# A change to a kernel

A Trainium2 kernel in Tile. Each change is traced through the code before it is run; then its result is given, and at the end why.

## The inputs

From the reference program:

~~~python
D_MODEL = 1024
BATCH = 1
SEQ = 2048
DEPTH = 1
CHUNK = 64
D_MIX = D_MODEL
LRU_WIDTH = D_MIX // 2
LRU_HEADS = 8
LRU_HEAD_DIM = LRU_WIDTH // LRU_HEADS
CONV_WIDTH = 4
LRU_C = 8.0
POOL_WIDTH = D_MIX - LRU_WIDTH
POOL_WINDOWS = (2, 4, 8, 16)
POOL_GROUPS = len(POOL_WINDOWS)
POOL_GROUP_DIM = POOL_WIDTH // POOL_GROUPS
D_IN = 2 * LRU_WIDTH + POOL_WIDTH
D_FF = ((8 * D_MODEL // 3 + 255) // 256) * 256
EPS = 1e-6
kernel_name = "hybrid_rglru_multiscale_pool_swiglu"
_first_inputs = setup_inputs
_narrow_inputs = setup_inputs
~~~

The reference program's inputs, by name, type and shape:

~~~text
x: float32 [1, 2048, 1024]
norm_mix_g: float32 [1, 1024]
w_in: float32 [1, 1024, 1536]
conv_w: float32 [1, 4, 512]
conv_b: float32 [1, 512]
gate_a_w: float32 [1, 8, 64, 64]
gate_a_b: float32 [1, 512]
gate_x_w: float32 [1, 8, 64, 64]
gate_x_b: float32 [1, 512]
lru_lambda: float32 [1, 512]
pool_w: float32 [1, 4, 128, 128]
pool_b: float32 [1, 512]
pool_scale: float32 [1, 512]
norm_lru_g: float32 [1, 512]
norm_pool_g: float32 [1, 512]
w_out: float32 [1, 1024, 1024]
norm_ffn_g: float32 [1, 1024]
ffn_w1: float32 [1, 1024, 2816]
ffn_w3: float32 [1, 1024, 2816]
ffn_w2: float32 [1, 2816, 1024]
final_norm_g: float32 [1024]
~~~

## The kernel

This version passes the check below.

~~~python
from contextlib import ExitStack
import numpy as np
import concourse.bass as bass
import concourse.tile as tile
from concourse import mybir
from concourse._compat import with_exitstack
F32 = mybir.dt.float32
F32R = mybir.dt.float32r
I32 = mybir.dt.int32
AF = mybir.ActivationFunctionType
ALU = mybir.AluOpType
PSUM = bass.MemoryType.PSUM
DRAM = bass.MemoryType.DRAM
P = 128
S = 2048
D = 1024
KC = D // P
W = 512
NB = W // P
NF = 22
T = 512
NCH = S // T
NH = 2
NP = NF // 2
WINDOWS = (2, 4, 8, 16)
EPS = 1e-6
N_BIG = {"x": 4, "r": 2, "m": 6, "o": 5}
N_T2 = {"up": 4, "tm": 2, "e": 2, "nr": 2, "r1": 1, "sx": 2, "sm": 3, "so": 3, "s": 4, "f": 5}
N_WSP, N_RAW = 4, 6
AHEAD = 400
FIRST = 1500
WARM = 9
GATES = 0
RSQRT_MAGIC = 1597463007.0
ON = {
    "w": "VP",
    "xc": "VPPV",
    "decay": "VAVA",
    "input": "PVPV",
    "gate": "PVVP",
    "norm": "VPVV",
    "sq_lru": "VPVV", "sq_pool": "PPVV", "sq_h1": "PVPPPVPP",
}
LAST = (
    (1, 0, T, "PPVPVPVV", (0, 1, 2, 3, 4, 6)),
    (0, 0, T // 2, "PPPPPPVV", (2, 5)),
    (0, T // 2, T, "PVVVVVVV", (2, 5)),
)
NOT_LAST = tuple((t, 0, T, "PPPPPPPP", (0, 2, 3, 5, 6)) for t in (1, 0))
SUM_AT = {("u", 1): (0, 7, 0), ("u", 2): (1, 8, 6), ("u", 3): (2, 9, 6), ("o", 1): (3, 7, 4)}
ORDER = "x1 m0 u1 x2 o0 x3 m1 u2 m2 u3 m3 o1 o2 H o3"
VEC = {}
_n = 0
for _name, _cols in (("g_mix", 8), ("conv_w", 16), ("conv_b", 4), ("ba", 4), ("bx", 4),
                     ("lam", 4), ("pool_b", 4), ("pool_s", 4), ("g_y", 8),
                     ("g_ffn", 8), ("g_out", 8)):
    VEC[_name] = (_n, _cols)
    _n += _cols
NV = _n
@with_exitstack
def trunk(ctx: ExitStack, tc: tile.TileContext, xT, w_io, w13, w2, gates, pool_w, w_inT, vecs,
          consts, outT):
    nc = tc.nc
    const = ctx.enter_context(tc.tile_pool(name="const", bufs=1))
    dram = ctx.enter_context(tc.tile_pool(name="dram", bufs=1, space=DRAM))
    vec = const.tile([P, NV], F32, name="vec")
    nc.sync.dma_start(vec, vecs)
    cst = const.tile([P, P + 16], F32, name="cst")
    ident = cst[:, 0:P]
    invc = cst[:, P:P + 16]
    ones = const.tile([P, 1], F32, name="ones")
    nc.vector.memset(ones, 1.0)
    warm = const.tile([P, 1], F32, name="warm")
    nc.scalar.activation(warm, ones, AF.Copy)
    def v(name, i=None):
        a, n = VEC[name]
        return vec[:, a:a + n] if i is None else vec[:, a + i:a + i + 1]
    hb = const.tile([P, 8], F32, name="hb")
    nc.vector.tensor_scalar(hb[:, 0:4], v("ba"), 0.5, None, ALU.mult)
    nc.vector.tensor_scalar(hb[:, 4:8], v("bx"), 0.5, None, ALU.mult)
    bs = const.tile([P, 4], F32, name="bs")
    nc.vector.tensor_tensor(bs, v("pool_b"), v("pool_s"), ALU.mult)
    def softplus_neg(lam):
        n = [0]
        def t(dt=F32):
            n[0] += 1
            return const.tile([P, 4], dt, name=f"sp{n[0]}", tag="sp", bufs=8)
        def ts(in0, s1, s2, o0, o1=None, dt=F32):
            o = t(dt)
            if o1 is None:
                nc.vector.tensor_scalar(o, in0, s1, None, o0)
            else:
                nc.vector.tensor_scalar(o, in0, s1, s2, o0, o1)
            return o
        def stt(in0, s, in1, o0, o1):
            o = t()
            nc.vector.scalar_tensor_tensor(o, in0, s, in1, o0, o1)
            return o
        neg = ts(lam, -1.0, None, ALU.mult)
        ab = t()
        nc.vector.tensor_tensor(ab, lam, neg, ALU.max)
        y = ts(ab, 80.0, -1.0, ALU.min, ALU.mult)
        magic = 12582912.0 + 127.0
        zn = ts(y, 1.4426950408889634, magic, ALU.mult, ALU.add)
        nf = ts(zn, magic, None, ALU.subtract)
        f = stt(nf, -0.693359375, y, ALU.mult, ALU.add)
        f = stt(nf, 2.12194440e-4, f, ALU.mult, ALU.add)
        coef = [1.0 / 5040, 1.0 / 720, 1.0 / 120, 1.0 / 24, 1.0 / 6, 0.5, 1.0, 1.0]
        p = ts(f, coef[0], coef[1], ALU.mult, ALU.add)
        for c in coef[2:]:
            q = t()
            nc.vector.tensor_tensor(q, p, f, ALU.mult)
            p = ts(q, c, None, ALU.add)
        pw = t(I32)
        nc.vector.tensor_scalar(pw, zn.bitcast(I32), 23, None, ALU.logical_shift_left)
        z = t()
        nc.vector.tensor_tensor(z, p, pw.bitcast(F32), ALU.mult)
        den = ts(z, 2.0, None, ALU.add)
        rec = t()
        nc.vector.reciprocal(rec, den)
        q = t()
        nc.vector.tensor_tensor(q, z, rec, ALU.mult)
        q2 = t()
        nc.vector.tensor_tensor(q2, q, q, ALU.mult)
        ks = [1.0 / k for k in (17, 15, 13, 11, 9, 7, 5, 3, 1)]
        p = ts(q2, ks[0], ks[1], ALU.mult, ALU.add)
        for c in ks[2:]:
            m = t()
            nc.vector.tensor_tensor(m, p, q2, ALU.mult)
            p = ts(m, c, None, ALU.add)
        l1p = stt(p, 2.0, q, ALU.mult, ALU.mult)
        return stt(neg, 0.0, l1p, ALU.max, ALU.add)
    h1_d = dram.tile([NCH, 2, P, NB, T], F32, name="h1_d")
    wp_d = dram.tile([NB, P, KC, P], F32, name="wp_d")
    h2_d = dram.tile([NCH, 2, P, NB, T], F32, name="h2_d")
    cio_d = dram.tile([20, 2, P, 2, W], F32, name="cio_d")
    c13_d = dram.tile([NP, 2, 7, P, 2, W], F32, name="c13_d")
    c2_d = dram.tile([NP, 7, P, 2, W], F32, name="c2_d")
    pool = ctx.enter_context(tc.tile_pool(name="pool", bufs=1))
    psum = ctx.enter_context(tc.tile_pool(name="psum", bufs=1, space=PSUM))
    def big(name, tag, dt=F32):
        return pool.tile([P, NB, T], dt, name=name, tag="big_" + tag, bufs=N_BIG[tag])
    def t2(name, tag, shape=(P, T), dt=F32):
        return pool.tile(list(shape), dt, name=name, tag="t2_" + tag, bufs=N_T2[tag])
    def wsp(name, shape):
        return pool.tile(list(shape), F32R, name=name, tag="wsp", bufs=N_WSP)
    n_kept = [0]
    def kept(cache):
        n_kept[0] += 1
        if n_kept[0] % 7 in (1, 3, 5):
            parts = []
            for i in range(2):
                t = pool.tile([P, W], F32, name="w_kept", tag="raw", bufs=N_RAW)
                nc.sync.dma_start(t, cache[:, i])
                parts.append(t.bitcast(F32R))
            return parts
        t = pool.tile([P, 2, W], F32, name="w_kept2", tag="wsp", bufs=N_WSP)
        nc.sync.dma_start(t, cache)
        t = t.bitcast(F32R)
        return t[:, 0], t[:, 1]
    def split_kept(src, cache, prepare=AHEAD, eng=None):
        w_ = wsp("w_hl", (P, 2, W))
        with tc.high_priority(prepare):
            split(w_[:, 0], w_[:, 1], src, eng)
        nc.sync.dma_start(cache, w_.bitcast(F32))
        return w_[:, 0], w_[:, 1]
    def load_raw(src, shape):
        raw = pool.tile(list(shape), F32, name="raw", tag="raw", bufs=N_RAW)
        nc.sync.dma_start(raw, src)
        return raw
    def bank(name):
        return psum.tile([P, T], F32, name=name, tag="mm", bufs=4)
    def bank_x(name, tag):
        return psum.tile([P, T], F32, name=name, tag="ps_" + tag, bufs=2)
    def small(name, n, dt=F32, **kw):
        return pool.tile([P, n], dt, name=name, **{"bufs": 2, **kw})
    def eng(what, i):
        return {"V": nc.vector, "P": nc.gpsimd}[ON[what][i % len(ON[what])]]
    def copy_a(out, in_):
        return nc.scalar.activation(out, in_, AF.Copy)
    def issue_after(later, earlier):
        tc.add_manual_dep(later.ins, earlier.ins.name, mybir.DependencyInfo(
            mybir.DependencyClass.NoSync, mybir.DependencyReason.DATA), reason="issue order")
    def split(hi, lo, src, eng=None):
        copy_a(hi, src)
        (eng or nc.vector).tensor_tensor(lo, src, hi.bitcast(F32), ALU.subtract)
    def mm3(ps, wh, wl, xh, xl, first, last, **kw):
        i = nc.tensor.matmul(ps, wh, xh, start=first, stop=False, **kw)
        nc.tensor.matmul(ps, wh, xl, start=False, stop=False, **kw)
        nc.tensor.matmul(ps, wl, xh, start=False, stop=last, **kw)
        return i
    last_nr = {}
    def norm_factor(ssq, width, tag="nr", ahead=0):
        with tc.high_priority(ahead):
            return spread(norm_root(ssq, width), tag)
    def norm_root(ssq, width):
        nt = ssq.shape[1] // P
        cols = bank_x("cols", "n")
        for t in range(nt):
            last_nr["sum"] = nc.tensor.matmul(cols[:, t:t + 1], ssq[:, t * P:(t + 1) * P], ones,
                                            start=(t == 0), stop=(t == nt - 1), skip_group_check=True)
            if t == 0:
                last_nr["first"] = last_nr["sum"]
        m = small("nr_m", nt, tag="nr_s", bufs=8)
        nc.vector.tensor_scalar(m, cols[:, 0:nt], 1.0 / width, EPS, ALU.mult, ALU.add)
        yi = small("nr_i", nt, I32, tag="nr_s", bufs=8)
        nc.vector.tensor_scalar(yi, m.bitcast(I32), -0.5, RSQRT_MAGIC, ALU.mult, ALU.add)
        y = yi.bitcast(F32)
        for k in range(3):
            a = small(f"nr_a{k}", nt, tag="nr_s", bufs=8)
            nc.vector.scalar_tensor_tensor(a, y, -0.5, y, ALU.mult, ALU.mult)
            b = small(f"nr_b{k}", nt, tag="nr_s", bufs=8)
            nc.vector.tensor_tensor(b, a, m, ALU.mult)
            y2 = small(f"nr_y{k}", nt, tag="nr_s", bufs=8)
            last_nr["root"] = nc.vector.scalar_tensor_tensor(y2, b, 1.5, y, ALU.add, ALU.mult)
            y = y2
        return y
    def spread(y, tag="nr"):
        nt = y.shape[1]
        bc = bank_x("bc", "n")
        for t in range(nt):
            last_nr["spread"] = nc.tensor.matmul(
                bc[:, t * P:(t + 1) * P], y[:, t:t + 1].broadcast_to([P, P]), ident,
                start=(t == 0), stop=(t == nt - 1), skip_group_check=True)
        r = t2("r", tag)[:, 0:nt * P]
        copy_a(r, bc[:, 0:nt * P])
        return r
    def add_sq(total, y, tag, eng):
        sq = t2("sq", tag)[:, 0:y.shape[1]]
        nc.scalar.activation(sq, y, AF.Square)
        if total is None:
            return sq
        eng.tensor_tensor(total, total, sq, ALU.add)
        return total
    gw = []
    def gate_weights():
        for i in range(2):
            raw = load_raw(gates[:, i * T:(i + 1) * T], (P, T))
            gw.append((t2("g_hi", "s", dt=F32R), t2("g_lo", "s", dt=F32R)))
            split(*gw[i], raw)
    def fold_pool(gi):
        maps = load_raw(pool_w, (P, NB, P))
        for h in range(2):
            wt = load_raw(w_inT[gi, :, NB * h:NB * (h + 1)], (P, NB, P))
            ps = bank_x("ps_w", "g")
            for k in range(NB):
                nc.tensor.matmul(ps[:, k * P:(k + 1) * P], wt[:, k], maps[:, gi],
                                 start=(k == 0), stop=(k == NB - 1), skip_group_check=True)
            w = t2("w_pool", "f", (P, NB, P))
            copy_a(w, ps.rearrange("p (k m) -> p k m", k=NB))
            nc.sync.dma_start(wp_d[gi, :, NB * h:NB * (h + 1)], w)
    state = {}
    lru_sum = {}
    def x_stage(c):
        parts, raws = [], []
        for h in range(2):
            x = big("x_raw", "r")
            if c == 0:
                for k in range(NB):
                    nc.scalar.dma_start(x[:, k], xT[c, h, :, k])
                if h == 0:
                    w0.extend(first_weights())
                    nc.sync.dma_start(cst, consts)
            else:
                nc.sync.dma_start(x, xT[c, h])
            raws.append(x)
        for h, x in enumerate(raws):
            xh, xl = big("x_hi", "x", F32R), big("x_lo", "x", F32R)
            for k in range(NB):
                g = v("g_mix", NB * h + k)
                with tc.high_priority(0 if c else AHEAD):
                    nc.scalar.activation(xh[:, k], x[:, k], AF.Copy, scale=g)
                    nc.vector.scalar_tensor_tensor(xl[:, k], x[:, k], g, xh[:, k].bitcast(F32),
                                                   ALU.mult, ALU.subtract)
            parts.append((xh, xl))
        total = None
        for h, x in enumerate(raws):
            for k in range(NB):
                with tc.high_priority(0 if c else FIRST):
                    total = add_sq(total, x[:, k], "sx" if c or total is None else ("sm", "so")[k % 2],
                                   nc.gpsimd if c else nc.vector)
        return norm_factor(total, D, "r1", 0 if c else FIRST), parts
    split_before = set()
    def weights(blk):
        if blk in split_before:
            return [kept(cio_d[blk, h]) for h in range(2)]
        split_before.add(blk)
        src = wp_d[blk - 8] if 8 <= blk < 12 else w_io[blk if blk < 8 else blk - 4]
        raw = [load_raw(src[:, NB * h:NB * (h + 1)], (P, NB, P)) for h in range(2)]
        return [split_kept(raw[h].rearrange("p k m -> p (k m)"), cio_d[blk, h], FIRST, eng("w", blk))
                for h in range(2)]
    unstored = []
    def first_weights():
        raw = {(h, b): load_raw(w_io[b, :, NB * h:NB * (h + 1)], (P, NB, P)) for h in range(2) for b in range(2)}
        ws = [[], []]
        for (h, b), r in raw.items():
            w_ = wsp("w_hl", (P, 2, W))
            with tc.high_priority(FIRST):
                split(w_[:, 0], w_[:, 1], r.rearrange("p k m -> p (k m)"))
            unstored.append((cio_d[b, h], w_))
            ws[b].append((w_[:, 0], w_[:, 1]))
        split_before.update((0, 1))
        return ws
    def project(blk0, nblk, parts, evacuate, at=None, first=False, stage=None):
        for i in range(nblk):
            if first and i == 3:
                gate_weights()
            if first and i == 7:
                for gi in range(NB):
                    fold_pool(gi)
            if first and i < 2:
                if i == 0:
                    side = [bank("ps"), bank("ps")]
                    for k in range(KC):
                        xh, xl = parts[k // NB]
                        col = slice(k % NB * P, k % NB * P + P)
                        for ps, ws in zip(side, w0):
                            wh, wl = ws[k // NB]
                            mm3(ps, wh[:, col], wl[:, col], xh[:, k % NB], xl[:, k % NB], k == 0, k == KC - 1)
                        if k % NB == NB - 1:
                            for _ in range(2):
                                cache, w_ = unstored.pop(0)
                                nc.sync.dma_start(cache, w_.bitcast(F32))
                with tc.high_priority(AHEAD):
                    evacuate(i, side[i])
                continue
            ws = weights(blk0 + i)
            ps = bank("ps")
            for k in range(KC):
                xh, xl = parts[k // NB]
                wh, wl = ws[k // NB]
                col = slice(k % NB * P, k % NB * P + P)
                i_ = mm3(ps, wh[:, col], wl[:, col], xh[:, k % NB], xl[:, k % NB], k == 0, k == KC - 1)
                if (i, k) == at:
                    issue_after(i_, last_nr["spread"])
                if SUM_AT.get(stage, (0,))[1:] == (i, k):
                    issue_after(lru_sum[SUM_AT[stage][0]], i_)
            with tc.high_priority(AHEAD):
                evacuate(i, ps)
    def u_stage(c, r1, parts):
        ul = big("u_l", "m")
        ug = big("u_g", "m")
        up = []
        def evacuate(blk, ps):
            if blk < 4:
                nc.vector.tensor_tensor(ul[:, blk], ps, r1, ALU.mult)
            elif blk < 8:
                nc.vector.tensor_tensor(ug[:, blk - 4], ps, r1, ALU.mult)
            else:
                gi = blk - 8
                u = t2(f"u_p{gi}", "up", (P, 16 + T))
                if c == 0:
                    nc.vector.memset(u[:, 0:16], 0.0)
                else:
                    nc.vector.tensor_copy(u[:, 0:16], state["halo_p", gi])
                nc.vector.tensor_tensor(u[:, 16:], ps, r1, ALU.mult)
                hl = small(f"hal_p{gi}", 16)
                nc.vector.tensor_copy(hl, u[:, T:T + 16])
                state["halo_p", gi] = hl
                up.append(u)
        project(0, 12, parts, evacuate, None if c else (3, 5), c == 0, ("u", c))
        return ul, ug, up
    def mixers(c, ul, ug, up):
        xc, t0, t1 = big("xc", "r" if c == NCH - 1 else "m"), big("t0", "m"), big("t1", "m")
        halo = state.get("halo_l")
        for b in range(NB):
            x, u = xc[:, b], ul[:, b]
            def tap(k):
                return v("conv_w", 4 * k + b)
            nc.vector.tensor_scalar(x, u, tap(3), v("conv_b", b), ALU.mult, ALU.add)
            for d in range(1, 4):
                nc.vector.scalar_tensor_tensor(x[:, d:], u[:, 0:T - d], tap(3 - d), x[:, d:],
                                               ALU.mult, ALU.add)
                if halo is not None:
                    nc.vector.scalar_tensor_tensor(x[:, 0:d], halo[:, 3 * b + 3 - d:3 * b + 3],
                                                   tap(3 - d), x[:, 0:d], ALU.mult, ALU.add)
            for gate, t in ((0, t0), (1, t1)):
                if gate == 0:
                    xh, xl = t2("xc_hi", "sm", dt=F32R), t2("xc_lo", "f", dt=F32R)
                    with tc.high_priority(AHEAD):
                        split(xh, xl, x, eng("xc", b))
                ps = bank_x("ps_g", "g")
                gh, gl = gw[gate]
                with tc.high_priority(GATES):
                    mm3(ps, gh[:, b * P:(b + 1) * P], gl[:, b * P:(b + 1) * P], xh, xl, True, True)
                nc.scalar.activation(t[:, b], ps, AF.Tanh, bias=hb[:, 4 * gate + b:4 * gate + b + 1], scale=0.5)
        hl = small("hal_l", 12)
        nc.vector.tensor_copy(hl.rearrange("p (b k) -> p b k", b=NB), ul[:, :, T - 3:])
        state["halo_l"] = hl
        for b in range(NB):
            d = t0[:, b]
            th = t2("th", "e")
            nc.scalar.activation(th, d, AF.Tanh, bias=sp2[:, b:b + 1], scale=sp2[:, b:b + 1])
            nc.scalar.activation(d, d, AF.Exp, bias=nsp4[:, b:b + 1], scale=nsp4[:, b:b + 1])
            nc.vector.scalar_tensor_tensor(d, d, 1.0, th, ALU.add, ALU.mult)
        for b in range(NB):
            d, ti, x = t0[:, b], t1[:, b], xc[:, b]
            m = t2("m", "e")
            nc.vector.scalar_tensor_tensor(m, d, 2.0, d, ALU.subtract, ALU.mult)
            nc.vector.tensor_scalar(m, m, -1.0, 1e-12, ALU.mult, ALU.max)
            nc.scalar.activation(m, m, AF.Sqrt, scale=0.25)
            if ON["decay"][b] == "A":
                nc.scalar.activation(d, d, AF.Copy, bias=1.0, scale=-1.0)
            else:
                nc.vector.tensor_scalar(d, d, -1.0, 1.0, ALU.mult, ALU.add)
            nc.vector.scalar_tensor_tensor(ti, ti, 1.0, x, ALU.add, ALU.mult)
            eng("input", b).tensor_tensor(ti, ti, m, ALU.mult)
            init = 0.0 if c == 0 else state["h", b]
            nc.vector.tensor_tensor_scan(x, d, ti, init, ALU.mult, ALU.add)
            hs = small(f"hs{b}", 1)
            nc.vector.tensor_copy(hs, x[:, T - 1:T])
            state["h", b] = hs
        for b in range(NB):
            nc.scalar.activation(ug[:, b], ug[:, b], AF.Gelu_apprx_tanh)
            eng("gate", b).tensor_tensor(ug[:, b], xc[:, b], ug[:, b], ALU.mult)
        yp = big("y_p", "r" if c == NCH - 1 else "m")
        for gi, w in enumerate(WINDOWS):
            u = up[gi]
            step, lo, cur = 1, 16 - (w - 1), u
            while step < w:
                nxt = t2("win", "tm", (P, 16 + T))
                a = lo + 2 * step - 1
                nc.gpsimd.tensor_tensor(nxt[:, a:], cur[:, a:], cur[:, a - step:16 + T - step], ALU.add)
                cur = nxt
                step *= 2
            pl = t2("pl", "sx")
            nc.vector.scalar_tensor_tensor(pl, cur[:, 16:], 1.0 / w, u[:, 16:], ALU.mult, ALU.subtract)
            if c == 0:
                first = small("first", 16)
                nc.vector.tensor_tensor(first[:, 0:w], cur[:, 16:16 + w], invc[:, 0:w], ALU.mult)
                nc.vector.tensor_tensor(pl[:, 0:w], first[:, 0:w], u[:, 16:16 + w], ALU.subtract)
            nc.scalar.activation(yp[:, gi], pl, AF.Identity, bias=bs[:, gi:gi + 1], scale=v("pool_s", gi))
        for y in (ug, yp):
            total = None
            for b in range(NB):
                total = add_sq(total, y[:, b], "sm", eng("sq_lru" if y is ug else "sq_pool", b))
            r = norm_factor(total, W, "nr", FIRST)
            if y is ug:
                lru_sum[c] = last_nr["first"]
            for b in range(NB):
                (eng("norm", b) if y is ug else nc.vector).tensor_tensor(y[:, b], y[:, b], r, ALU.mult)
        return ug, yp
    def y_split(ys):
        parts = []
        for grp, y in enumerate(ys):
            yh, yl = big("y_hi", "o", F32R), big("y_lo", "o", F32R)
            for b in range(NB):
                g = v("g_y", grp * NB + b)
                with tc.high_priority(FIRST):
                    nc.scalar.activation(yh[:, b], y[:, b], AF.Copy, scale=g)
                    nc.vector.scalar_tensor_tensor(yl[:, b], y[:, b], g, yh[:, b].bitcast(F32),
                                                   ALU.mult, ALU.subtract)
            parts.append((yh, yl))
        return parts
    def out_stage(c, parts):
        if c == NCH - 2:
            tiles = [big("h1", "x"), big("h1", "x")]
        else:
            tiles = [big("h1", "o")] + [t2("h1", "f").unsqueeze(1) for _ in range(NB)]
        hs, parts_of = [], []
        for x in tiles:
            n = x.shape[1]
            h, k = divmod(len(hs), NB)
            nc.sync.dma_start(x, xT[c, h, :, k:k + n])
            parts_of.append((x, h, k, n))
            hs += [x[:, i] for i in range(n)]
        total = [None]
        def evacuate(dc, ps):
            nc.vector.tensor_tensor(hs[dc], ps, hs[dc], ALU.add)
            total[0] = add_sq(total[0], hs[dc], "so", eng("sq_h1", dc))
        project(12, KC, parts, evacuate, stage=("o", c))
        for x, h, k, n in parts_of:
            nc.sync.dma_start(h1_d[c, h, :, k:k + n], x)
        r2 = norm_factor(total[0], D, "nr", AHEAD)
        def scale(after=None):
            for x, h, k, n in parts_of:
                for i in range(n):
                    j = nc.vector.scalar_tensor_tensor(x[:, i], x[:, i], v("g_ffn", NB * h + k + i), r2,
                                                       ALU.mult, ALU.mult)
                    if after:
                        issue_after(j, after)
                nc.sync.dma_start(h2_d[c, h, :, k:k + n], x)
        if c < NCH - 1:
            scale()
        else:
            later.append(scale)
    def a_part(hf, i, j, kk, tag="up"):
        t = t2("a", tag)
        nc.sync.dma_start(t, h2_d[2 * hf + i, j, :, kk])
        return t
    def h_load(hf, i, j, tag):
        hi, lo = big("h_hi", tag, F32R), big("h_lo", tag)
        nc.sync.dma_start(lo, h2_d[2 * hf + i, j])
        return hi, lo
    def split_at(q, kk, src):
        split(q[0][:, kk], q[1][:, kk].bitcast(F32R), src)
    def done(q):
        return q[0], q[1].bitcast(F32R)
    def h_direct(hf, i, j, tag):
        q = h_load(hf, i, j, tag)
        for kk in range(NB):
            split_at(q, kk, q[1][:, kk])
        return done(q)
    def h_s3(hf):
        q = h_load(hf, 0, 0, "m")
        for kk in range(NB):
            a = a_part(hf, 1, 0, kk)
            nc.vector.tensor_tensor(a, q[1][:, kk], a, ALU.subtract)
            split_at(q, kk, a)
        return done(q)
    def h_s124(hf):
        q1, q2, q4 = h_load(hf, 1, 0, "x"), h_load(hf, 0, 0, "o"), h_load(hf, 0, 1, "o")
        for kk in range(NB):
            a = a_part(hf, 1, 1, kk, "up" if hf else "sm")
            nc.vector.tensor_tensor(a, q1[1][:, kk], a, ALU.add)
            split_at(q1, kk, a)
            nc.vector.tensor_tensor(a, a, q2[1][:, kk], ALU.subtract)
            split_at(q2, kk, a)
            nc.vector.tensor_tensor(a, q4[1][:, kk], a, ALU.subtract)
            split_at(q4, kk, a)
        return done(q1), done(q2), done(q4)
    def ffn1(hf, j, w, ops, s, after):
        A11, S3, A12, A22 = ops[0]
        def quarter(r, c):
            return load_raw(w13[j, w, r, c], (P, NB, P)).rearrange("p k m -> p (k m)") if hf == 0 else None
        def comb(name, a, b, tag="up"):
            if hf:
                return None
            t = t2(name, tag)
            nc.gpsimd.tensor_tensor(t, a, b, ALU.subtract)
            return t
        def product(n, ps, a, b, fresh):
            wh, wl = split_kept(b, c13_d[j, w, n]) if hf == 0 else kept(c13_d[j, w, n])
            for kk in range(NB):
                col = slice(kk * P, kk * P + P)
                mm3(ps, wh[:, col], wl[:, col], a[0][:, kk], a[1][:, kk],
                    fresh and kk == 0, kk == NB - 1, skip_group_check=True)
        X, Y = bank("ps"), bank("ps")
        b11 = quarter(0, 0)
        product(0, X, A11, b11, True)
        u2 = t2("u2", "tm")
        with tc.high_priority(AHEAD):
            copy_a(u2, X)
        yield
        b22, b12 = quarter(1, 1), quarter(0, 1)
        product(1, Y, S3, comb("t3", b22, b12, "r1"), True)
        u3 = t2("u3", "tm")
        with tc.high_priority(AHEAD):
            copy_a(u3, Y)
        yield
        b21 = quarter(1, 0)
        product(2, X, A12, b21, False)
        after(X, 0)
        yield
        t1 = comb("t1", b12, b11)
        tt2 = comb("t2_", b22, t1)
        product(3, Y, A22, comb("t4", b21, tt2, "r1"), False)
        yield
        S1, S2, S4 = ops[1]
        Z, V = bank("ps"), bank("ps")
        product(4, Z, S2, tt2, True)
        nc.vector.tensor_tensor(u2, Z, u2, ALU.add)
        after((Y, u2), 2)
        nc.gpsimd.tensor_tensor(u3, u3, u2, ALU.add)
        yield
        product(5, V, S1, t1, True)
        with tc.high_priority(AHEAD):
            nc.vector.tensor_tensor(u3, V, u3, ALU.add)
        after((u3, None), 3)
        yield
        product(6, V, S4, b22, False)
        after((V, u2), 1)
        yield
    def ffn_gate(hf, j, ops):
        s = {}
        def quarter(q):
            s[q] = t2("s", "s")
            return s[q]
        def after(C, q):
            if q == 0:
                nc.scalar.activation(quarter(0), C, AF.Silu)
                return
            if q == 3:
                nc.scalar.activation(quarter(q), C[0], AF.Silu)
                return
            last["gate"] = nc.vector.tensor_tensor(quarter(q), C[0], C[1], ALU.add)
            nc.scalar.activation(s[q], s[q], AF.Silu)
        gates_out.append(s)
        yield from ffn1(hf, j, 0, ops, s, after)
    def ffn_up(hf, j, ops, s):
        def after(C, q):
            if q == 0:
                nc.vector.tensor_tensor(s[0], C, s[0], ALU.mult)
            else:
                t = t2("c", "nr") if q == 2 else C[1] if q == 1 else C[0]
                if q != 3:
                    nc.vector.tensor_tensor(t, C[0], C[1], ALU.add)
                (nc.gpsimd if q == 3 else nc.vector).tensor_tensor(s[q], s[q], t, ALU.mult)
        list(ffn1(hf, j, 1, ops, s, after))
    def operand(src, tag="f"):
        f = t2("f_hi", tag, dt=F32R), t2("f_lo", tag, dt=F32R)
        with tc.high_priority(AHEAD):
            split(*f, src)
        return f
    def ffn2(hf, j, s, acc, G):
        def quarter(r, c):
            return load_raw(w2[j, r, c], (P, W)) if hf == 0 else None
        a11, a12, a21, a22 = (s[q] for q in range(4))
        def comb(name, a, b, tag="up"):
            if hf:
                return None
            t = t2(name, tag)
            nc.gpsimd.tensor_tensor(t, a, b, ALU.subtract)
            return t
        def product(n, banks, a, b, fresh):
            wh, wl = split_kept(b, c2_d[j, n]) if hf == 0 else kept(c2_d[j, n])
            for dp, ps in enumerate(banks):
                col = slice(P * dp, P * (dp + 1))
                mm3(ps, wh[:, col], wl[:, col], a[0], a[1], fresh, True, skip_group_check=True)
        def add(banks, dst, by):
            for dp, ps in enumerate(banks):
                if by == "V":
                    nc.vector.tensor_tensor(dst[dp], ps, dst[dp], ALU.add)
                else:
                    e = t2("e", "e")
                    copy_a(e, ps)
                    nc.gpsimd.tensor_tensor(dst[dp], dst[dp], e, ALU.add)
        def banks(name):
            return [bank_x(name, "gn"[dp % 2]) for dp in range(NB)]
        def half(op, a, b, out=None):
            out = t2("sf", "nr") if out is None else out
            with tc.high_priority(AHEAD):
                nc.vector.tensor_tensor(out, a, b, op)
            return out
        g = [G[:, dp] for dp in range(NB)]
        c11, c12, c21, c22 = acc[0][0:NB], acc[0][NB:], acc[1][0:NB], acc[1][NB:]
        Y = banks("pY")
        b22, b12 = quarter(1, 1), quarter(0, 1)
        product(0, Y, operand(half(ALU.subtract, a11, a21)), comb("t3", b22, b12, "r1"), True)
        add(Y, c22, "P" if hf else "V")
        yield
        b11 = quarter(0, 0)
        t1 = comb("t1", b12, b11)
        tt2 = comb("t2_", b22, t1)
        b21 = quarter(1, 0)
        product(1, Y, operand(a22), comb("t4", b21, tt2, "r1"), False)
        add(Y, c21, "V")
        yield
        X = banks("pX")
        product(2, X, operand(a11), b11, True)
        if j:
            add(X, g, "P" if hf else "V")
        else:
            for dp in range(NB):
                copy_a(g[dp], X[dp])
        yield
        product(3, X, operand(a12), b21, False)
        add(X, c11, "V")
        yield
        s1 = half(ALU.add, a21, a22)
        s2 = half(ALU.subtract, s1, a11)
        Z = banks("pZ")
        product(4, Z, operand(s2), tt2, True)
        add(Z, g, "P")
        yield
        V = banks("pV")
        product(5, V, operand(s1), t1, True)
        add(V, c22, "V")
        yield
        product(6, V, operand(half(ALU.subtract, a12, s2, s2)), b22, False)
        add(V, c12, "V")
        yield
    def fold(acc, G):
        for dp in range(NB):
            for c in (acc[1][dp], acc[1][NB + dp], acc[0][NB + dp]):
                nc.gpsimd.tensor_tensor(c, c, G[:, dp], ALU.add)
    def ffn2_last(hf, s, acc):
        end = hf == NH - 1
        ws = []
        for h in range(2):
            for b in range(2):
                cache = c2_d[NP - 1, 2 * h + b]
                ws.append(split_kept(load_raw(w2[NP - 1, b, h], (P, W)), cache, 0) if hf == 0
                          else kept(cache))
        f = {q: operand(s[q], tag) for q, tag in ((2, "f"), (3, "f"), (0, "up" if end else "e"),
                                                  (1, "up" if end else "f"))}
        scales = []
        for t, a, z, *how in LAST if end else NOT_LAST:
            piece = [y[:, a:z] for y in acc[t]]
            for dc, y in enumerate(piece):
                ps = bank("p2")[:, 0:z - a]
                col = slice(P * (dc % NB), P * (dc % NB + 1))
                for b in range(2):
                    wh, wl = ws[2 * (dc // NB) + b]
                    fh, fl = f[2 * t + b]
                    i = mm3(ps, wh[:, col], wl[:, col], fh[:, a:z], fl[:, a:z], b == 0, b == 1)
                    if end and (t, a, dc, b) == (0, 0, 4, 0):
                        issue_after(i, last_nr["sum"])
                nc.vector.tensor_tensor(y, ps, y, ALU.add)
            scales.append(final_norm(hf, t, a, z, piece, *how))
            if (t, a, z) != (0, 0, T // 2):
                for scale in scales:
                    scale()
                scales.clear()
    halves = {}
    def load_acc(hf):
        first = []
        for h in range(2):
            halves[h] = big("acc", "r")
            nc.sync.dma_start(halves[h], h1_d[2 * hf, h])
            first += [halves[h][:, k] for k in range(NB)]
        second = []
        for dc in range(KC):
            a = t2("acc", ("sx", "sx", "sm", "sm", "sm", "so", "so", "so")[dc])
            nc.sync.dma_start(a, h1_d[2 * hf + 1, dc // NB, :, dc % NB])
            second.append(a)
        return first, second
    held = []
    def final_norm(hf, t, a, z, acc, sq_on, on_pool):
        end = hf == NH - 1
        total = None
        for k, y in enumerate(acc):
            with tc.high_priority(FIRST if end else 0):
                total = add_sq(total, y, "s" if end else "f", nc.vector if sq_on[k] == "V" else nc.gpsimd)
        for k in on_pool:
            nc.scalar.activation(acc[k], acc[k], AF.Copy, scale=v("g_out", k))
        with tc.high_priority(AHEAD if end else 0):
            root = norm_root(total, D)
        for i in held:
            issue_after(i, last_nr["root"])
        held.clear()
        def scale():
            with tc.high_priority(AHEAD if end else 0):
                r = spread(root)
            for k, y in enumerate(acc):
                if k in on_pool:
                    nc.gpsimd.tensor_tensor(y, y, r, ALU.mult)
                else:
                    i = nc.vector.scalar_tensor_tensor(y, y, v("g_out", k), r, ALU.mult, ALU.mult)
                    if end and t:
                        held.append(i)
                    elif end:
                        issue_after(i, last_nr["root"])
                h, k = divmod(k, NB)
                if z - a == T:
                    nc.sync.dma_start(outT[2 * hf + t, h, :, k], y)
                elif k % 2:
                    nc.sync.dma_start(outT[2 * hf + t, h, :, k - 1:k + 1, a:z], halves[h][:, k - 1:k + 1, a:z])
        return scale
    def h_first(hf):
        return h_direct(hf, 0, 0, "x"), h_s3(hf), h_direct(hf, 0, 1, "m"), h_direct(hf, 1, 1, "m")
    x, u, y = {}, {}, {}
    later, last = [], {}
    def run(*stages):
        for stage, c in stages:
            if stage == "x":
                x[c] = x_stage(c)
            elif stage == "u":
                u[c] = u_stage(c, *x.pop(c))
            elif stage == "m":
                y[c] = mixers(c, *u.pop(c))
            else:
                out_stage(c, y_split(y.pop(c)))
    w0 = []
    idle = t2("idle", "so")
    nc.gpsimd.memset(idle, 0.0)
    z = t2("idle_r", "so", dt=F32R)
    nc.gpsimd.tensor_copy(z, idle)
    ps = bank("ps_idle")
    for i in range(WARM):
        nc.tensor.matmul(ps, z[:, 0:P], z, start=True, stop=True)
    run(("x", 0), ("u", 0))
    sp = softplus_neg(v("lam"))
    sp2 = const.tile([P, 4], F32, name="sp2")
    nc.vector.tensor_scalar(sp2, sp, 2.0, None, ALU.mult)
    nsp4 = const.tile([P, 4], F32, name="nsp4")
    nc.vector.tensor_scalar(nsp4, sp, -4.0, None, ALU.mult)
    ops = None
    for w in ORDER.split():
        if w == "H":
            ops = [h_first(0), None]
        else:
            run((w[0], int(w[1])))
    gates_out = []
    gate = ffn_gate(0, 0, ops)
    for _ in range(2):
        next(gate)
    for hf in range(NH):
        ops[1] = h_s124(hf)
        list(gate)
        while later:
            later.pop()(last["gate"])
        acc = load_acc(hf)
        G = big("G", "o")
        for j in range(NP):
            s = gates_out.pop(0)
            if j == NP - 1:
                fold(acc, G)
            ffn_up(hf, j, ops, s)
            if j < NP - 1:
                streams = {"f": ffn2(hf, j, s, acc, G), "g": ffn_gate(hf, j + 1, ops)}
                for which in "fg" * 7:
                    next(streams[which])
        if hf + 1 < NH:
            ops = [h_first(hf + 1), None]
            gate = ffn_gate(hf + 1, 0, ops)
            for _ in range(4):
                next(gate)
        ffn2_last(hf, s, acc)
def kernel(**inputs):
    import concourse.bacc as _bacc
    from concourse.bass_utils import run_bass_kernel_spmd as _run
    def blocks(w, n, m):
        k = w.shape[0] // P
        return w.reshape(k, P, n, m).transpose(2, 1, 0, 3)
    def cols(a):
        return np.asarray(a).reshape(-1, P).T
    i = {k: np.asarray(a) for k, a in inputs.items()}
    f32 = np.float32
    arrays = {}
    arrays["xT"] = i["x"][0].reshape(NCH, T, 2, NB, P).transpose(0, 2, 4, 3, 1)
    w_io = np.concatenate([blocks(i["w_in"][0, :, :2 * W], 8, P), blocks(i["w_out"][0], 8, P)])
    arrays["w_io"] = w_io
    w13 = np.stack([blocks(i["ffn_w1"][0], NP, 2 * P), blocks(i["ffn_w3"][0], NP, 2 * P)], axis=1)
    arrays["w13"] = w13.reshape(NP, 2, P, 2, NB, 2, P).transpose(0, 1, 3, 5, 2, 4, 6)
    arrays["w2"] = i["ffn_w2"][0].reshape(NP, 2, P, 2, W).transpose(0, 1, 3, 2, 4)
    gates = np.zeros((P, 8, P), f32)
    for gi, name in enumerate(("gate_a_w", "gate_x_w")):
        for b in range(4):
            gates[0:64, 4 * gi + b, 0:64] = i[name][0, 2 * b]
            gates[64:128, 4 * gi + b, 64:128] = i[name][0, 2 * b + 1]
    arrays["gates"] = gates.reshape(P, 8 * P)
    arrays["pool_w"] = i["pool_w"][0].transpose(1, 0, 2)
    arrays["w_inT"] = i["w_in"][0, :, 2 * W:].reshape(KC, P, NB, P).transpose(2, 3, 0, 1)
    vec = {
        "g_mix": cols(i["norm_mix_g"]), "conv_w": cols(i["conv_w"]), "conv_b": cols(i["conv_b"]),
        "ba": cols(i["gate_a_b"]), "bx": cols(i["gate_x_b"]), "lam": cols(i["lru_lambda"]),
        "pool_b": cols(i["pool_b"]), "pool_s": cols(i["pool_scale"]),
        "g_y": np.concatenate([cols(i["norm_lru_g"]), cols(i["norm_pool_g"])], axis=1),
        "g_ffn": cols(i["norm_ffn_g"]), "g_out": cols(i["final_norm_g"]),
    }
    arrays["vecs"] = np.concatenate([vec[n] for n in VEC], axis=1)
    cst = np.zeros((P, P + 16), f32)
    cst[:, 0:P] = np.eye(P, dtype=f32)
    cst[:, P:] = (1.0 / np.arange(1, 17)).astype(f32)
    arrays["consts"] = cst
    nc = _bacc.Bacc("TRN2", target_bir_lowering=False, num_devices=1, dynamic_dma_scratch_size=64)
    arrays = {n: np.ascontiguousarray(a) for n, a in arrays.items()}
    args = [nc.dram_tensor(n, a.shape, mybir.dt.from_np(a.dtype), kind="ExternalInput").ap()
            for n, a in arrays.items()]
    out = nc.dram_tensor("outT", (NCH, 2, P, NB, T), F32, kind="ExternalOutput").ap()
    with tile.TileContext(nc, schedule_with_timeline_sim=True) as tc:
        trunk(tc, *args, out)
    r = _run(nc, [arrays], core_ids=[0])
    o = np.asarray(r.results[0]["outT"])
    return np.ascontiguousarray(o.transpose(0, 4, 1, 3, 2)).reshape(1, S, D)
~~~

## The check

Each version is built for the chip and then run in the instruction-level simulator with its race detector on. The run must end, and the outputs must be finite and agree with the reference within bounds. A version can fail by a data race, a semaphore race, a deadlock, NaN or inf, wrong values, a read of memory that it has not written, or a refusal by the build. The simulator fills memory that was never written with NaN and refuses most reads of bytes that still belong to an earlier tile. Tile gives a tile its slot at its first write; tiles of one tag take their slots in the order in which the code first writes them, while other ready work may be reordered; a deadlock over slots is found when the kernel is built. The race detector takes semaphore waits and drains, with what follows from them, as order. Queue order serves between TensorE's matmuls and transposes, except in the row-tile case below; on another engine it does not order a compute instruction's write after an earlier compute instruction's read, whatever the distance. It also counts as data races, when nothing orders them, two engines on one PSUM bank and 32-partition quadrant, reads included; two matmuls from different row tiles of one tiling mode into one bank and quadrant; and two Pool instructions in which different Q7 cores both read or both write the same 16 partitions, the cores being counted from each operand's start partition. A wait on an engine's compute instruction covers its earlier compute instructions. Most reads of SBUF or PSUM bytes last written under another tensor's name are refused, padding included.

## Change 1, to the kernel above

~~~diff
--- before.py
+++ after.py
@@ -201,17 +201,21 @@
                                             start=(t == 0), stop=(t == nt - 1), skip_group_check=True)
             if t == 0:
                 last_nr["first"] = last_nr["sum"]
-        m = small("nr_m", nt, tag="nr_s", bufs=8)
+        n = [2 * KC]
+        def there(dt=F32):
+            n[0] += KC
+            o = cols[:, n[0]:n[0] + nt]
+            return o.bitcast(I32) if dt is I32 else o
+        m = there()
         nc.vector.tensor_scalar(m, cols[:, 0:nt], 1.0 / width, EPS, ALU.mult, ALU.add)
-        yi = small("nr_i", nt, I32, tag="nr_s", bufs=8)
-        nc.vector.tensor_scalar(yi, m.bitcast(I32), -0.5, RSQRT_MAGIC, ALU.mult, ALU.add)
-        y = yi.bitcast(F32)
+        y = there()
+        nc.vector.tensor_scalar(y.bitcast(I32), m.bitcast(I32), -0.5, RSQRT_MAGIC, ALU.mult, ALU.add)
         for k in range(3):
             a = small(f"nr_a{k}", nt, tag="nr_s", bufs=8)
             nc.vector.scalar_tensor_tensor(a, y, -0.5, y, ALU.mult, ALU.mult)
             b = small(f"nr_b{k}", nt, tag="nr_s", bufs=8)
-            nc.vector.tensor_tensor(b, a, m, ALU.mult)
-            y2 = small(f"nr_y{k}", nt, tag="nr_s", bufs=8)
+            nc.vector.tensor_tensor(b, m, a, ALU.mult)
+            y2 = there() if k < 2 else small("nr_y", nt, tag="nr_s", bufs=8)
             last_nr["root"] = nc.vector.scalar_tensor_tensor(y2, b, 1.5, y, ALU.add, ALU.mult)
             y = y2
         return y
~~~

### Trace

1. The diff, in order.
- `m = small(...)` becomes `m = there()`: columns of the PSUM tile `cols` (tag `ps_n`, bufs 2) replace an SBUF tile of tag `nr_s`.
- `n = [2 * KC]` and `there`: a column counter into `cols`, advanced by KC = 8 per call.
- `yi` goes. `y = there()` is written through `y.bitcast(I32)`.
- `b`: the operands of the product are swapped, `m` first and `a` second.
- `y2`: PSUM columns for k = 0 and 1, an SBUF tile `nr_y` for k = 2.
- The line that forms `a` is unchanged text, but its `y` has moved.

2. Columns of `there`. The counter starts at 16, so the calls give 24 (`m`), 32 (`y`), 40 (`y2` of k = 0) and 48 (`y2` of k = 1). `nt` is `ssq.shape[1] // P`: 4 for a 512-wide total, 2 for the 256-wide pieces of `LAST`. The ranges are therefore 24:28, 32:36, 40:44 and 48:52, and the sums occupy 0:4. Nothing overlaps, and column 51 is far inside 512. The element size is 4 bytes, so offsets 96, 128, 160 and 192 are aligned and the 4-byte write rule for PSUM holds. The I32 write is 4 bytes as well.

3. Can the written bits or another name spoil a read? `m` is written at 24:28 by the first `tensor_scalar` before `m.bitcast(I32)` reads it. `y` is written through its I32 view before the first `a`, and both views belong to the tile `cols`. Each `y2` is written before the next trip reads it. The sum matmuls, with `start=(t == 0)`, finish before these writes, because the first `tensor_scalar` reads all of `cols[:, 0:nt]`. No matmul writes the tile afterwards. Every read has its own earlier writer.

4. Bank conflict on `ps_n`? After the sums, only VectorE touches `cols`: PE is done through the read of 0:nt, and ScalarE reads `bc`, which is another tile. A later tile in the same slot (`bc`, `pZ` and the like with "n") must wait for the release of `cols`, which depends on all its accessors, the last being the k = 2 instruction reading 48:52. Same-engine read-after-write between the VectorE instructions is tracked by tile access as before. No unordered pair appears.

5. Slots. `cols` lives longer, up to the end of the root. Does anything in the root need a second `ps_n` slot? No: `spread` takes `bc` only after `norm_root` returned, and its `y` is the SBUF `nr_y`. So `cols` can be freed without `bc`. The `nr_s` tag now sees 3 + 3 + 1 = 7 tiles per call instead of 11. In `LAST` one root stays live across the next call, and 1 + 7 = 8 fits the 8 buffers. No cycle.

6. The matmul operand in `spread`: `y[:, t:t + 1].broadcast_to([P, P])`. TensorE cannot read PSUM. The returned `y` is the k = 2 tile, from `small("nr_y", ...)`, in SBUF. That operand stays legal.

7. VectorE operands, instruction by instruction, for k = 0.
- `tensor_scalar(m, cols[:, 0:nt], ...)`: one PSUM input, PSUM output.
- `tensor_scalar(y.bitcast(I32), m.bitcast(I32), ...)`: one PSUM input.
- `scalar_tensor_tensor(a, y, -0.5, y, ALU.mult, ALU.mult)`: in0 is `cols[:, 32:36]` and in1 is `cols[:, 32:36]`. Both tensor inputs are in PSUM.
- `tensor_tensor(b, m, a, ALU.mult)`: `m` in PSUM, `a` in SBUF; one.
- `scalar_tensor_tensor(y2, b, 1.5, y, ...)`: `b` in SBUF, `y` in PSUM; one.

8. Is the third one allowed? The Trainium skill's page on PSUM says a VectorE instruction may take at most one tensor input from PSUM, and that with two the chip reads the second as zeros without an error. Its exemptions are pointer scalars and the match pairs. The -0.5 is an immediate and the two `y` are both tensor streams, so neither exemption covers it. That both name the same bytes is no exemption on that page either.

9. The other trips. For k = 1, `y` is columns 40:44, again twice in `a`. For k = 2, `y` is columns 48:52, again twice. So all three squarings break the rule, in every call of `norm_root`, starting with the one of `x_stage(0)`. No schedule avoids it.

10. What would follow if the instruction ran with the second input as zero: `a` = 0, `b` = `m * 0` = 0, `y2` = (0 + 1.5) * y. Three trips give 3.375 times the magic-number seed in place of the refined root. Every RMS factor would be about 3.4 times too large: finite, and wrong at the output through the final norm.

11. Weighing. Columns, written bits, bank order, slots and the TensorE operand close. The certain fault is the squaring with two PSUM tensor inputs, an operand combination that the hardware rules exclude. It stands in the instruction itself, so it can be met while the kernel is built, ahead of any run. If the build lets it through, the same line gives finite wrong values by step 10. The forecast is a refusal by the build, with wrong values the second possibility.

Verdict before the run: the build refuses it (chance of passing: 5 in 100).

### Result

The version was refused by the build.

~~~text
AssertionError: scalar_tensor_tensor: in0 and in1 cannot both be in PSUM; an instruction reads at most one non-scalar input from PSUM (copy one to SBUF first)
  line 761, in run: x[c] = x_stage(c)
  line 286, in x_stage: return norm_factor(total, D, "r1", 0 if c else FIRST), parts
  line 195, in norm_factor: return spread(norm_root(ssq, width), tag)
  line 215, in norm_root: nc.vector.scalar_tensor_tensor(a, y, -0.5, y, ALU.mult, ALU.mult)
~~~

## Trying a fix

Steps 7 to 9 already found this: line 215's `scalar_tensor_tensor` takes `y` as in0 and in1, both in `cols`, first reached through `x_stage(0)` at line 286. One operand must come from SBUF on all three trips, while `m` and the estimates stay in PSUM.

~~~diff
--- before.py
+++ after.py
@@ -213,5 +213,7 @@
         for k in range(3):
             a = small(f"nr_a{k}", nt, tag="nr_s", bufs=8)
-            nc.vector.scalar_tensor_tensor(a, y, -0.5, y, ALU.mult, ALU.mult)
+            yc = small(f"nr_c{k}", nt, tag="nr_s", bufs=8)
+            nc.vector.tensor_copy(yc, y)
+            nc.vector.scalar_tensor_tensor(a, yc, -0.5, y, ALU.mult, ALU.mult)
             b = small(f"nr_b{k}", nt, tag="nr_s", bufs=8)
             nc.vector.tensor_tensor(b, m, a, ALU.mult)
~~~

Each squaring now has `yc` in SBUF and one `y` in PSUM, with equal values. The tag `nr_s` sees 10 tiles per call, below the original 11, and few live together. All readers of `cols` after the sums are VectorE instructions that end before `spread` reads the root, so no slot cycle is visible. The remaining risk is a schedule or PSUM view fault that the refusal hid; it looks small. Chance of passing: 88 in 100.

The patched version passed the check.

The run confirms that one SBUF operand per squaring passes the check; it was not run on a chip. The patch cures the fault for the check. `m`, the seed and the first two estimates stay in PSUM, as the change wanted. It gives up part of the saving in `nr_s` tiles, ten per call instead of seven, and adds a `tensor_copy` per trip. The copies hold equal values, and all three trips are mended.

## Why change 1 failed

The rule that decides the case is the limit of one PSUM tensor input per VectorE instruction; the message gives it, and so does the Trainium skill's page on PSUM. The squaring stands unchanged in the passing kernel. There `yi` and every `nr_y` tile came from `small`, in SBUF, which protected it.

On a chip. The build refuses this version, so no program exists and nothing reaches a chip.

The trace in hindsight. The forecast was right. Step 7 decided it by listing the operands of each VectorE instruction, and step 8 tied the squaring to the one-PSUM-input limit; both hold. Step 11 left open whether the build would refuse or let the line through to wrong values; the message settles it as a refusal. Step 10 was not run, and the build stopped before the later trips and calls of step 9. The patched version passed with the column layout, PSUM writes and view of steps 2 to 4 in place. Its ten `nr_s` tiles per call exceed the eight buffers, so the sum 1 + 7 = 8 in step 5 was not what it needed: slots are reused within a call once their readers are done.

To carry over. When a change moves a VectorE operand from SBUF to PSUM, list both tensor inputs of every instruction that reads it; a square that names one tile twice has two PSUM inputs.
